# A change to a kernel

A Trainium2 kernel in raw Bass. Each change is traced through the code before it is run; then its result is given, and at the end why.

## The inputs

From the reference program:

~~~python
D_MODEL = 1024
BATCH = 1
SEQ = 256
DEPTH = 1
N_MEM = 256
SB_HEADS = 8
SB_HEAD_DIM = 64
SB_WIDTH = SB_HEADS * SB_HEAD_DIM
ML_HEADS = 4
ML_HEAD_DIM = 128
ML_WIDTH = ML_HEADS * ML_HEAD_DIM
ML_CONV = 4
ML_CHUNK = 128
XA_HEADS = 4
XA_HEAD_DIM = 128
XA_WIDTH = XA_HEADS * XA_HEAD_DIM
N_BRANCH = 3
D_FF = 2816
FF_CONV = 3
Q_BLOCK = 128
EPS = 1e-6
IN_SIZES = (SB_WIDTH, SB_WIDTH, SB_WIDTH, ML_WIDTH, ML_WIDTH, ML_WIDTH, ML_WIDTH,
            ML_HEADS, ML_HEADS, XA_WIDTH, N_BRANCH * D_MODEL)
IN_TOTAL = sum(IN_SIZES)
DEPTH_2 = 2
MEM_LEN = 256
HG_HEADS = 8
HG_KDIM = 128
HG_VDIM = 128
HG_QK_W = HG_HEADS * HG_KDIM
HG_WIDTH = HG_HEADS * HG_VDIM
HG_CHUNK = 64
MLA_HEADS = 8
MLA_NOPE = 64
MLA_ROPE = 32
MLA_VDIM = 64
MLA_WIDTH = MLA_HEADS * MLA_VDIM
MLA_Q_RANK = 256
MLA_KV_RANK = 128
ROPE_THETA = 10000.0
MEM_HEADS = 4
MEM_HDIM = 128
MEM_WIDTH = MEM_HEADS * MEM_HDIM
MIX_WIDTH = HG_WIDTH + MLA_WIDTH + MEM_WIDTH
IN_WIDTH = sum(IN_SIZES_2)
RMS_EPS = 1e-6
def setup_inputs(seed=0):
    out = dict(first_inputs(seed))
    for name, value in second_inputs(seed + 1).items():
        if name != "x":
            out[name + "_2"] = value
    return out
def setup_inputs(seed=0):
    import zlib
    import numpy as np
    out = dict(_drawn_inputs(seed))
    spreads = {}
    factors = {'g_mix': 3.499,
     'ml_conv_b': 8.0,
     'ml_b_i': 64.0,
     'ml_g_out': 8.0,
     'g_mem': 8.0,
     'xa_g_q': 8.0,
     'xa_g_k': 8.0,
     'g_ffn': 3.784,
     'ff_conv_b': 7.596,
     'mem_2': 6.149,
     'hgrn_lb_logits_2': 4.042,
     'hgrn_out_norm_2': 8.0,
     'mla_q_norm_2': 8.0,
     'mla_kv_norm_2': 8.0,
     'w_mla_uq_2': 4.52,
     'w_mla_uk_2': 5.019,
     'w_mla_uv_2': 2.892,
     'w_mem_k_2': 6.875,
     'w_mem_v_2': 5.94}
    for name, (base, spread) in spreads.items():
        noise = np.random.default_rng([zlib.crc32(name.encode()), seed]).standard_normal(out[name].shape)
        drawn = base * np.exp(spread * noise) if base else spread * noise
        out[name] = __import__('jax').numpy.asarray(drawn.astype(out[name].dtype))
    for name, factor in factors.items():
        out[name] = (out[name] * factor).astype(out[name].dtype)
    return out
~~~

## The kernel

This version passes the check below. Parts that the changes do not touch are left out, as marked.

~~~python
import contextlib
import math
import numpy as np
import concourse.bass as bass
from concourse import mybir
F32 = mybir.dt.float32
F32R = mybir.dt.float32r
U32 = mybir.dt.uint32
I32 = mybir.dt.int32
ALU = mybir.AluOpType
ACT = mybir.ActivationFunctionType
AX = mybir.AxisListType
P = 128
SEQ, DM = 256, 1024
NB = SEQ // P
KT = DM // P
# ... lines 17 to 23 left out
FT = D_FF // P
HG_H, HG_D = 8, 128
# ... lines 26 to 29 left out
HALVES = (64, 32, 16, 8, 4, 2, 1)
# ... lines 31 to 70 left out
CONST, CONST_AT, TREE = constants()
# ... lines 72 to 79 left out
def block1_groups(a):
# ... lines 81 to 87 left out
    groups = [("xak", wide(a["w_mem_kv"][0], 0)), ("xav", wide(a["w_mem_kv"][0], 512))]
# ... lines 89 to 102 left out
    for c in range(2):
        groups.append((f"down{c}", wide(a["w_down"][0], c * 512, rows=D_FF)))
    return groups
def layer_groups(a, L):
# ... lines 107 to 114 left out
    hg = {f"{name}{c}": wide(w, o[name] + c * 512) for name in ("hgq", "hgf", "hgi", "hgg") for c in range(2)}
    groups = [("memq", wide(w, o["memq"])), ("memg", wide(w, o["memg"])),
              ("ckv", wide(w, o["ckv"], Q_RANK + KV_RANK + ROPE)), ("mlag", wide(w, o["mlag"]))]
    groups += [(f"memout{c}", wide(out, c * 512, row=1536, rows=512)) for c in range(2)]
# ... lines 119 to 125 stand in the diff
    if L + 1 < LAYERS:
        groups += [("memk", wide(a["w_mem_k_2"][L + 1], 0)), ("memv", wide(a["w_mem_v_2"][L + 1], 0))]
    return groups
FEATURE_MAJOR = ("sbq", "sbk", "mlq", "mlk", "up", "memk", "memq", "memg", "mlag", "hgf", "hgq", "hgg")
N1, N2 = 38, 24
SLOTS = 4
SPLIT = 6
class Signals:
    def __init__(self, new):
        self.consts = new("consts")
        self.ident_in = new("ident_in")
# ... lines 137 to 139 left out
        self.x_in = new("x_in")
        self.tree_in = new("tree_in")
        self.mem2_ok = new("mem2_ok")
        self.mem_in = new("mem_in")
# ... lines 144 to 151 left out
        self.act_chain = new("act_chain")
# ... lines 153 to 231 left out
        self.hg_u = new("hg_u")
# ... lines 233 to 245 left out
        self.hg_w = new("hg_w")
# ... lines 247 to 250 left out
        self.hg_r = new("hg_r")
        self.hg_y = new("hg_y")
# ... lines 253 to 261 left out
def stack_kernel(nc, a, out):
    groups = [((None, name), ps) for name, ps in block1_groups(a)]
    for L in range(LAYERS):
# ... lines 265 to 284 left out
    with ctx:
# ... lines 286 to 290 left out
        act_hi = sb("act_hi", [P, KT, SEQ], F32R)
        act_lo = sb("act_lo", [P, KT, SEQ], F32R)
        y_hi = sb("y_hi", [P, FT, SEQ], F32R)
        y_lo = sb("y_lo", [P, FT, SEQ], F32R)
        tree = sb("tree_r", [P, NB, 1 + len(HALVES), P], F32R)
        X = sb("X", [P, NB, DM])
        const = sb("const", [P, CONST.shape[1]])
# ... lines 298 to 301 left out
        cur = sb("cur", [P, 4 + 2 * KT])
# ... lines 303 to 306 left out
        epsb = sb("epsb", [P, 2])
        posi = sb("posi", [P, NB], I32)
        turns = sb("turns", [P, NB * ROPE // 2], I32)
        arena = sb("arena", [P, 16384])
# ... lines 311 to 333 left out
        w_loaded = [ctx.enter_context(nc.semaphore(f"w_loaded{i}")) for i in range(SLOTS)]
# ... lines 335 to 337 left out
            def link(ins):
                count[0] += 1
                ins.then_inc(sem, 1)
                eng.wait_ge(sem, count[0])
# ... lines 342 to 344 left out
        def out_of(name, L):
            g = place[L, name]
            return evac[g % 2], g // 2 + 1
        def bank(name, L=None):
            return proj[place[L, name] % 2][:, :, :]
        def tiles(name, L=None):
            return bank(name, L).rearrange("p b (j t) -> p (b j) t", t=SEQ)
        def stage(n, L):
            return s.mixed, n if L is None else STAGES1 + STAGES2 * L + n
        def pieces_until(name, L):
            return min(number[L, name][-1] + SPLIT, len(pieces))
        def ahead_of(name, L, n):
            return min(number[L, name][n] + SPLIT, len(pieces))
        MEM = ar(4096, NB, DM)
# ... lines 359 to 383 left out
        HF, HT, HX, HU = (ar(n * 2048, 8, SEQ) for n in range(4))
        AT, AC = ar(0, HG_H, TRI), ar(3072, 16, 32)
        HZ = [ar(4096 + n * 2048, 4, 2, SEQ) for n in range(2)]
        HQT, HKT, HV, HGT = ar(14336, 8, SEQ), ar(10240, 8, SEQ), ar(12288, NB, DM), ar(8192, 8, SEQ)
        LNG, LNB = ar(12288, DM), ar(13312, DM)
        LF_hi = y_hi[:, 0:8, :].rearrange("p k t -> p (k t)").rearrange("p (b d) -> p b d", b=NB)
        LF_lo = y_lo[:, 0:8, :].rearrange("p k t -> p (k t)").rearrange("p (b d) -> p b d", b=NB)
        C_hi, C_lo = y_hi[:, 8:11, :], y_lo[:, 8:11, :]
        MEM_hi, MEM_lo = y_hi[:, 14:22, :], y_lo[:, 14:22, :]
        STG8, STG44, STG10, STG16 = arena[0:8, 14336:15360], arena[0:44, 15360:15872], arena[0:10, 15872:16000], arena[0:16, 16000:16128]
        TREE_IN = ar(12288, 2048)
        def halves(mul, u, i):
            l = 4 * (u % 2) + i
            half = P if l == 0 else HALVES[l - 1]
            heads = slice(u // 2 * 2, u // 2 * 2 + 2)
            z = HZ[u % 2][:, i, :, :].rearrange("p h t -> p (h t)").rearrange("p (n s x) -> p n s x", s=2, x=half)
            k, q = HKT[:, heads, :], HQT[:, heads, :]
            kq = bass.AP(tensor=k.tensor, offset=k.offset, ap=[k.ap[0], [2 * half, SEQ // half], [q.offset - k.offset + half, 2], [1, half]])
            return mul(z, z, kq, ALU.mult)
        def pair_of(v, p):
            return v[:, 2 * p:2 * p + 2, :]
        def both(v, b_step, n):
            return bass.AP(tensor=v.tensor, offset=v.offset, ap=[v.ap[0], [TRI, 2], [b_step, 2], [1, n]])
# ... lines 407 to 416 stand in the diff
                view = raw[c % SLOTS][:, 0:k * n].rearrange("p (k c) -> p k c", c=n)
                for src, _, cols, shift in loads:
                    sp.dma_start(view[:, :, shift:shift + cols], src).then_inc(w_loaded[c % SLOTS], 16)
            sp.wait_ge(s.ln_x, LAYERS)
            sp.dma_start(out[0, 0:P], X[:, 0, :]).then_inc(s.out_done, 16)
            sp.wait_ge(*stage(STAGES2, LAYERS - 1))
            sp.dma_start(out[0, P:SEQ], X[:, 1, :]).then_inc(s.out_done, 16)
# ... lines 424 to 430 stand in the diff
            pool.dma_start(gout[:, :], a["ml_g_out"].rearrange("l h d -> l (h d)").to_broadcast([P, 512])).then_inc(s.rows_in, 16)
            for b in range(NB):
# ... lines 433 to 436 left out
            for L in range(LAYERS):
                if L + 1 < LAYERS:
                    pool.wait_ge(*(stage(8, None) if L == 0 else stage(STAGES2, L - 1)))
# ... lines 440 to 446 left out
        def _(pe):
            mm = nc.tensor.matmul
            def project(name, L, hi, lo, tile0=0, ready=None, part=None, half=None):
                g, ps, at = place[L, name], shape[L, name], number[L, name]
                begin_at, end_at = part or (0, len(ps))
                if g >= 2 and begin_at == 0:
                    pe.wait_ge(evac[g % 2], g // 2)
                o_feature, o_token = tiles(name, L), bank(name, L)
                total = sum(piece_dims(loads)[0] for loads in ps)
                seen = sum(piece_dims(loads)[0] for loads in ps[:begin_at])
                k0 = tile0 + seen
                for n in range(begin_at, end_at):
                    loads = ps[n]
                    slot = at[n] % SPLIT
                    pe.wait_ge(s.w_lo, at[n] + 1)
                    k, cols = piece_dims(loads)
                    if ready is not None:
                        ready(seen + k)
                    wh = whi[slot][:, 0:k * cols].rearrange("p (k c) -> p k c", c=cols)
                    wl = wlo[slot][:, 0:k * cols].rearrange("p (k c) -> p k c", c=cols)
                    last = None
                    if name.rstrip("0123456789") in FEATURE_MAJOR:
                        for j in range(cols // P):
                            o = o_feature[:, j, :]
                            for i in range(k):
                                begin, end = seen + i == 0, seen + i == total - 1
                                wc = slice(j * P, (j + 1) * P)
                                mm(o, wh[:, i, wc], hi[:, k0 + i, :], start=begin and j % 2 == 0, stop=False, skip_group_check=True)
                                mm(o, wh[:, i, wc], lo[:, k0 + i, :], start=False, stop=False, skip_group_check=True)
                                last = mm(o, wl[:, i, wc], hi[:, k0 + i, :], start=False, stop=end, skip_group_check=True)
                    else:
                        for b in range(NB):
                            o = o_token[:, b, 0:cols]
                            tb = slice(b * P, (b + 1) * P)
                            for i in range(k):
                                begin, end = seen + i == 0, seen + i == total - 1
                                mm(o, hi[:, k0 + i, tb], wh[:, i, :], start=begin, stop=False)
                                mm(o, hi[:, k0 + i, tb], wl[:, i, :], start=False, stop=False)
                                last = mm(o, lo[:, k0 + i, tb], wh[:, i, :], start=False, stop=end)
                            if half is not None and n == len(ps) - 1 and b == 0:
                                last.then_inc(half, 1)
                    last.then_inc(s.w_used, 1)
                    k0 += k
                    seen += k
# ... lines 491 to 521 left out
            pe.wait_ge(s.ident_in, 16)
# ... lines 523 to 526 left out
            pe.wait_ge(*stage(1, None))
            pe.wait_ge(s.mem_in, 32)
            turn(KT, lambda k, b: MEM[:, b, k * P:(k + 1) * P])
            project("xak", None, MEM_hi, MEM_lo, ready=lambda k: pe.wait_ge(s.mem_lo, k))
            pe.wait_ge(*stage(2, None))
# ... lines 532 to 534 left out
            pe.wait_ge(*stage(3, None))
# ... lines 536 to 558 left out
            for grp, more in enumerate((("mlq", "mlk"), ("mlv", "mlo"))):
                if grp:
                    pe.wait_ge(s.sb_yl, 1)
                else:
                    pe.wait_ge(*stage(4, None))
# ... lines 564 to 584 left out
            pe.wait_ge(*stage(5, None))
# ... lines 586 to 623 left out
            pe.wait_ge(*stage(6, None))
# ... lines 625 to 636 left out
            pe.wait_ge(*stage(7, None))
# ... lines 638 to 642 left out
            pe.wait_ge(*stage(8, None))
            for c in range(FT // 2):
                project(f"up{c}", None, act_hi, act_lo)
            project("down0", None, y_hi, y_lo, ready=lambda k: pe.wait_ge(s.ff_l, (k + 1) // 2))
            project("down1", None, y_hi, y_lo, part=(0, 5))
            def layer(L):
# ... lines 649 to 659 left out
                else:
                    pe.wait_ge(*stage(STAGES2, L - 1))
# ... lines 662 to 664 left out
                pe.wait_ge(*stage(1, L))
# ... lines 666 to 675 left out
                pe.wait_ge(*stage(2, L))
# ... lines 677 to 681 left out
                pe.wait_ge(*stage(3, L))
# ... lines 683 to 701 left out
                project("hgf1", L, act_hi, act_lo)
# ... lines 703 to 713 left out
                    last.then_inc(s.mla_pt, 1)
                pe.wait_ge(s.mla_tk, 8 * L + 8)
# ... lines 716 to 736 stand in the diff
                    for b in range(NB):
                        for j in range(4):
# ... lines 739 to 745 stand in the diff
                        pe.wait_ge(s.hg_ll, 4 * L + (4 if u else 2))
                    for i in range(4):
# ... lines 748 to 783 left out
                def pair_bank(p):
                    return bank(f"hgo{p}", L) if p < 3 else mix[:, 0:2, :]
                def outputs(p):
# ... lines 787 to 792 left out
                    for hd in range(2):
                        h = 2 * p + hd
                        o = pair_bank(p)[:, 0, hd * SEQ:(hd + 1) * SEQ]
                        mm(o, HV[:, 0, h * P:(h + 1) * P], AT[:, h, 0:SEQ], start=True, stop=False)
                        last = mm(o[:, P:SEQ], HV[:, 1, h * P:(h + 1) * P], AT[:, h, SEQ:TRI], start=False, stop=True)
                    last.then_inc(s.hg_o, 1)
                def squares(p):
                    pe.wait_ge(s.hg_sq, 4 * L + p + 1)
                    mm(pair_bank(p)[:, 1, :], ones, pair_of(HKT, p), start=True, stop=True).then_inc(s.hg_ss, 1)
                def y_ready(k):
                    pe.wait_ge(s.hg_yl, 4 * L + k // 2)
                decays(0)
                for u in range(UNITS):
# ... lines 806 to 820 stand in the diff
                project("hgout0", L, y_hi, y_lo, ready=y_ready, part=(0, 1))
                squares(3)
                project("hgout0", L, y_hi, y_lo, ready=y_ready, part=(1, 3))
                project("hgout1", L, y_hi, y_lo, part=(0, 3))
                project("hgout0", L, y_hi, y_lo, ready=y_ready, part=(3, 4))
                project("hgout1", L, y_hi, y_lo, part=(3, 4), half=s.tok_half)
# ... lines 827 to 831 left out
        def _(act):
            fn = nc.scalar.activation
            split = [0]
            def split_until(n):
                while split[0] < n:
                    c = split[0]
                    act.wait_ge(w_loaded[c % SLOTS], loaded[c])
                    if c >= SPLIT:
                        act.wait_ge(s.w_used, c - SPLIT + 1)
                    w = dims[c][0] * dims[c][1]
                    fn(whi[c % SPLIT][:, 0:w], raw[c % SLOTS][:, 0:w], ACT.Copy).then_inc(s.w_hi, 1)
                    split[0] += 1
            def leave(name, L, dst, func=ACT.Copy):
                split_until(pieces_until(name, L))
                act.wait_ge(*done(name, L))
                if name.rstrip("0123456789") in FEATURE_MAJOR:
                    src = tiles(name, L)
                else:
                    src = bank(name, L)[:, :, 0:piece_dims(shape[L, name][0])[1]]
                fn(dst, src, func).then_inc(out_of(name, L)[0], 1)
# ... lines 852 to 859 left out
            def turned(what, L, n, dst, scale, at=0):
# ... lines 861 to 863 left out
                for k in range(at, at + n):
                    if k % 2 == 0:
                        act.wait_ge(s.tr_done, banks + k // 2 + 1)
                    fn(dst[:, k, :], mix[:, k // 2, (k % 2) * SEQ:(k % 2 + 1) * SEQ], ACT.Copy, scale=scale(k)).then_inc(s.tr_hi, 1)
            def attend_exp(i, PB, scale):
                for h in range(4):
                    act.wait_ge(s.at_m, 4 * i + h + 1)
                    for b in range(NB):
                        n = 2 * h + b
                        fn(PB[:, n, :], mix[:, h, b * SEQ:(b + 1) * SEQ], ACT.Exp, bias=stat[:, 80 + n:81 + n], scale=scale,
# ... lines 874 to 878 left out
            def attend_out(i, PB, y0, gated):
                for n in range(2):
                    if gated:
                        act.wait_ge(s.at_g, 2 * (i - 1) + n + 1)
                        src = PB[:, 2 * n:2 * n + 2, :]
                    else:
                        act.wait_ge(s.at_y, 2 * i + n + 1)
                        src = mix[:, n, :].rearrange("p (h t) -> p h t", h=2)
                    fn(y_hi[:, y0 + 2 * n:y0 + 2 * n + 2, :], src, ACT.Copy).then_inc(s.at_yh, 1)
# ... lines 888 to 895 stand in the diff
            act.dma_start(STG44[:, 0:384].rearrange("j (t p) -> j t p", p=P),
                           a["ff_conv_w"][0].rearrange("t (j p) -> j t p", p=P)).then_inc(s.params, 16)
            act.dma_start(STG44[:, 384:512], a["ff_conv_b"][0].rearrange("(j p) -> j p", p=P)).then_inc(s.params, 16)
            act.dma_start(STG10[0:1, :], a["xa_g_q"]).then_inc(s.params, 16)
            act.dma_start(STG10[1:2, :], a["xa_g_k"]).then_inc(s.params, 16)
            act.dma_start(STG10[2:4, :], a["hgrn_out_norm_2"]).then_inc(s.params, 16)
# ... lines 902 to 921 stand in the diff
                act.wait_ge(s.norm_r, 1)
                act.wait_ge(*done(name, None))
                for b in range(NB):
                    last = fn(dst[:, b, :], bank(name)[:, b, :], ACT.Copy, scale=FIRST_R[:, b:b + 1])
# ... lines 926 to 933 left out
            link(fn(stat[:, 112:128], LBX, ACT.Abs))
            link(fn(stat[:, 112:128], stat[:, 112:128], ACT.Exp, scale=-1.0))
            fn(stat[:, 112:128], stat[:, 112:128], ACT.Ln, bias=1.0).then_inc(s.lb_b, 1)
# ... lines 937 to 942 left out
            for j in range(8):
                if j % 2 == 0:
                    act.wait_ge(s.xa_t, j // 2 + 1)
                fn(QKT[:, j, :], mix[:, j // 2, (j % 2) * SEQ:(j % 2 + 1) * SEQ], ACT.Copy, scale=cols3[:, j // 4:j // 4 + 1]).then_inc(s.xa_tk, 1)
# ... lines 947 to 951 left out
            act.wait_ge(*stage(4, None))
            for grp in range(2):
# ... lines 954 to 957 left out
                fn(SBA, z, ACT.Abs, scale=SB_D ** -0.5).then_inc(s.sb_a, 1)
                act.wait_ge(s.sb_a, grp + 1)
                link(fn(SBA, SBA, ACT.Exp, scale=-1.0))
                fn(SBA, SBA, ACT.Ln, bias=1.0).then_inc(s.sb_l, 1)
# ... lines 962 to 966 left out
                fn(SBA, SBB, ACT.Exp, scale=SB_D ** -0.5).then_inc(s.sb_x, 1)
# ... lines 968 to 972 left out
                fn(y_hi[:, 4 + 2 * grp:6 + 2 * grp, :], mix[:, 0, :].rearrange("p (j t) -> p j t", t=SEQ), ACT.Copy).then_inc(s.sb_yh, 1)
# ... lines 974 to 979 left out
            fn(l8, l8, ACT.Ln, bias=1.0).then_inc(s.ml_ln, 1)
# ... lines 981 to 986 left out
            fn(ROWS[3][0:4, :], ROWS[2][0:4, :], ACT.Exp, scale=-1.0).then_inc(s.ml_em, 1)
            act.wait_ge(s.ml_conv, 1)
            fn(CV, CV, ACT.Silu).then_inc(s.ml_qk, 1)
            gate(0, 1)
            act.wait_ge(s.ml_d, 1)
            fn(MLD, MLD, ACT.Exp).then_inc(s.ml_de, 1)
# ... lines 993 to 999 left out
            act.wait_ge(*stage(6, None))
# ... lines 1001 to 1017 left out
            def hidden_gate(c):
                act.wait_ge(*out_of(f"up{c}", None))
                fn(FU[c % 2][:, 2:4, :], FU[c % 2][:, 2:4, :], ACT.Silu).then_inc(s.ff_s, 1)
            def hidden_upper(c):
                act.wait_ge(s.ff_m, c + 1)
                fn(y_hi[:, 2 * c:2 * c + 2, :], FG[c % 2], ACT.Copy).then_inc(s.ff_h, 1)
# ... lines 1024 to 1040 left out
            def layer(L):
# ... lines 1042 to 1065 left out
                fn(stat[:, 68:72], stat[:, 68:72], ACT.Exp, scale=-0.5).then_inc(s.ck_ss, 1)
# ... lines 1067 to 1082 left out
                def below_one(half):
                    h = slice(4 * half, 4 * half + 4)
                    act.wait_ge(*out_of(f"hgf{half}", L))
# ... lines 1086 to 1097 left out
                def latent_out(grp):
                    act.wait_ge(s.mla_g, 2 * L + grp + 1)
                    fn(y_hi[:, 8 + 2 * grp:10 + 2 * grp, :], LY, ACT.Copy).then_inc(s.mla_yh, 1)
                for n, dst in enumerate((LQT, LKT)):
                    for pr in range(4):
                        act.wait_ge(s.mla_t, 8 * L + 4 * n + pr + 1)
                        fn(dst[0:QK_D, 2 * pr:2 * pr + 2, :], mix[0:QK_D, pr, :].rearrange("p (h t) -> p h t", h=2), ACT.Copy).then_inc(s.mla_tk, 1)
                below_one(0)
                leave("hgf1", L, HF[:, 4:8, :])
                link(below_one(1))
                shares(0)
                split_until(ahead_of("hgq1", L, 2))
                fn(HT, HT, ACT.Ln, bias=1.0).then_inc(s.hg_l, 1)
                shares_turned(0)
# ... lines 1112 to 1135 stand in the diff
                        fn(LF_hi[:, b, half * 512:half * 512 + 512], mix[:, 2 * half + b, :], ACT.Copy).then_inc(s.hg_lh, 1)
                def keys(b, e):
                    act.wait_ge(s.hg_n, L + 1)
                    for j in range(b, e):
                        fn(HKT[:, j, :], HKT[:, j, :], ACT.Exp, bias=cur[:, 12 + j:13 + j]).then_inc(s.hg_x, 1)
                def weights(u):
                    if u >= 2:
                        act.wait_ge(s.hg_pr, 8 * L + u - 1)
                    for i in range(4):
                        act.wait_ge(s.hg_d, 32 * L + 4 * u + i + 1)
                        fn(HZ[u % 2][:, :, i // 2, (i % 2) * P:(i % 2 + 1) * P], mix[:, i % 2, :].rearrange("p (l t) -> p l t", l=4), ACT.Exp).then_inc(s.hg_e, 1)
                def pair_bank(p):
                    return bank(f"hgo{p}", L) if p < 3 else mix[:, 0:2, :]
                def square(p):
                    act.wait_ge(s.hg_o, 4 * L + p + 1)
                    fn(pair_of(HKT, p), pair_bank(p)[:, 0, :].rearrange("p (h t) -> p h t", h=2), ACT.Square).then_inc(s.hg_sq, 1)
                def sums(p):
                    act.wait_ge(s.hg_ss, 4 * L + p + 1)
                    act.wait_ge(s.hg_w, 4 * L + p + 1)
                    fn(pair_of(HKT, p), pair_bank(p)[:, 1, :].rearrange("p (h t) -> p h t", h=2), ACT.Copy).then_inc(out_of(f"hgo{p}", L)[0], 1)
# ... lines 1156 to 1197 stand in the diff
                act.wait_ge(s.ln_v, L + 1)
                fn(stat[:, 76:78], stat[:, 72:76].rearrange("p (b m) -> p b m", m=2)[:, :, 1], ACT.Sqrt, bias=epsb[:, 1:2]).then_inc(s.ln_r, 1)
                if L + 1 < LAYERS:
                    leave("memk", L, MKT)
# ... lines 1202 to 1204 left out
        def _(dve):
            tt, ts, stt = nc.vector.tensor_tensor, nc.vector.tensor_scalar, nc.vector.scalar_tensor_tensor
            copy = nc.vector.tensor_copy
            split = [0]
            def split_until(n):
                while split[0] < n:
                    c = split[0]
                    w = dims[c][0] * dims[c][1]
                    dve.wait_ge(s.w_hi, c + 1)
                    tt(wlo[c % SPLIT][:, 0:w], raw[c % SLOTS][:, 0:w], f32(whi[c % SPLIT][:, 0:w]), ALU.subtract).then_inc(s.w_lo, 1)
                    split[0] += 1
# ... lines 1216 to 1220 left out
            def turned(what, L, n, hi, lo, scale, at=0, each=None):
# ... lines 1222 to 1224 left out
                for k in range(at, at + n):
                    if k % 2 == 0:
                        dve.wait_ge(s.tr_hi, ntiles + min(k + 2, at + n))
                    src = mix[:, k // 2, (k % 2) * SEQ:(k % 2 + 1) * SEQ]
# ... lines 1229 to 1235 left out
            def attend_shares(i, PB, scale):
                for h in range(4):
# ... lines 1238 to 1240 left out
                    ts(m, m, scale, None, ALU.mult).then_inc(s.at_m, 1)
# ... lines 1242 to 1246 left out
            def attend_out(i, PB, y0, gate):
                for n in range(2):
                    hs = slice(2 * n, 2 * n + 2)
                    src = mix[:, n, :].rearrange("p (h t) -> p h t", h=2)
                    if gate is not None:
                        dve.wait_ge(s.at_y, 2 * i + n + 1)
                        tt(PB[:, hs, :], src, gate[:, hs, :], ALU.mult).then_inc(s.at_g, 1)
                        src = PB[:, hs, :]
                    dve.wait_ge(s.at_yh, 2 * i + n + 1)
                    y = slice(y0 + 2 * n, y0 + 2 * n + 2)
                    last = tt(y_lo[:, y, :], src, f32(y_hi[:, y, :]), ALU.subtract)
                return last
            def add_to_x(name, L):
# ... lines 1260 to 1262 left out
                x = X[:, :, c * 512:(c + 1) * 512]
                tt(x, bank(name, L), x, ALU.add).then_inc(out_of(name, L)[0], 1)
            link = links(dve, s.dve_chain)
            nc.vector.memset(epsb[:, 0:1], EPS)
            nc.vector.memset(epsb[:, 1:2], LN_EPS).then_inc(s.eps_ok, 1)
            dve.wait_ge(s.par_t, 1)
            copy(cols1[:, 0:3, :].rearrange("p v k -> p (v k)"), mix[:, 0, 0:24]).then_inc(s.mixed, 1)
            dve.wait_ge(*stage(1, None))
            split_until(1)
# ... lines 1272 to 1278 stand in the diff
            turned("h", None, KT, act_hi, act_lo, lambda k: cols1[:, 0, k:k + 1]).then_inc(s.mixed, 1)
            split_until(pieces_until("xav", None))
# ... lines 1281 to 1286 left out
            dve.wait_ge(s.consts, 16)
# ... lines 1288 to 1290 left out
            nc.vector.memset(cur[:, 4:12], NEG)
            nc.vector.memset(cur[:, 12:20], 0.0)
            copy(cur[:, 0:1], cols3[:, 2:3])
            copy(cur[:, 1:3], cols3[:, 4:6])
# ... lines 1295 to 1322 left out
            nc.vector.tensor_reduce(stat[:, 0:16], QK_SQ, AX.X, ALU.add).then_inc(s.xa_ss, 1)
# ... lines 1324 to 1379 left out
            src, dst = 0, 1
            for n in range(8):
# ... lines 1382 to 1384 left out
                src, dst = dst, src
# ... lines 1386 to 1425 left out
            nc.vector.tensor_reduce(stat[:, 48:56], MLSQ, AX.X, ALU.add).then_inc(s.ml_ss, 1)
# ... lines 1427 to 1432 left out
            turned("ml", None, 4, y_hi[:, 8:12, :], y_lo[:, 8:12, :], None).then_inc(s.mixed, 1)
# ... lines 1434 to 1453 left out
            def hidden_lower(c):
                dve.wait_ge(s.ff_h, c + 1)
                y = slice(2 * c, 2 * c + 2)
                tt(y_lo[:, y, :], FG[c % 2], f32(y_hi[:, y, :]), ALU.subtract).then_inc(s.ff_l, 1)
# ... lines 1458 to 1476 left out
            def layer(L):
# ... lines 1478 to 1493 left out
                ts(X[:, :, :], X[:, :, :], ALPHA, None, ALU.mult).then_inc(s.mixed, 1)
# ... lines 1495 to 1511 left out
                turned("c", L, 3, C_hi, C_lo, lambda k: cur[:, 1 + k:2 + k]).then_inc(s.mixed, 1)
# ... lines 1513 to 1542 left out
                def maxima(grp):
# ... lines 1544 to 1546 left out
                    nc.vector.tensor_reduce(stat[:, 84:88], LS[:, :, P:TRI], AX.X, ALU.max, negate=True).then_inc(s.mla_m, 1)
# ... lines 1548 to 1552 left out
                def latent_out(grp, signal):
                    dve.wait_ge(s.mla_y, 2 * L + grp + 1)
                    y, two = slice(8 + 2 * grp, 10 + 2 * grp), slice(2 * grp, 2 * grp + 2)
# ... lines 1556 to 1559 left out
                    tt(y_lo[:, y, :], LY, f32(y_hi[:, y, :]), ALU.subtract).then_inc(signal, 1)
                maxima(0)
                shares(0)
                split_until(ahead_of("hgq1", L, 2))
                dve.wait_ge(*out_of("hgf0", L))
                dve.wait_ge(*out_of("hgf1", L))
                dve.wait_ge(s.hg_l, L + 1)
# ... lines 1567 to 1597 stand in the diff
                        dve.wait_ge(s.hg_x, 8 * L + u + 2)
                    for i in range(4):
                        last = halves(tt, u, i)
                    last.then_inc(s.hg_z, 1)
                def keep(u):
                    dve.wait_ge(s.hg_pr, 8 * L + u + 1)
                    pair = u // 2
                    heads = slice(2 * pair, 2 * pair + 2)
                    ac = AC[:, 4 * pair:4 * pair + 4, :]
                    def masked(l, src):
                        return nc.vector.copy_predicated(ac, over(level[:, l - 3, :], 4), src.rearrange("p (n t) -> p n t", n=4))
                    if u % 2 == 0:
                        copy(AT[:, heads, P:SEQ], mix[:, 2, 0:SEQ].rearrange("p (h t) -> p h t", h=2))
                        copy(both(AT[0:64, heads, 64:P], SEQ, 64), mix[0:64, 2, SEQ:512].rearrange("p (h b t) -> p h b t", h=2, b=2))
                        for n in range(2):
                            rows = slice(64 * n, 64 * n + 32)
# ... lines 1614 to 1620 left out
                def diagonal(p):
                    heads = slice(2 * p, 2 * p + 2)
                    dve.wait_ge(s.hg_cp, 8 * L + 2 * p + 2)
                    for j in range(4):
                        rows = slice(32 * j, 32 * j + 32)
                        last = copy(both(AT[rows, heads, 32 * j:32 * j + 32], SEQ, 32), AC[rows, 4 * p:4 * p + 4, :].rearrange("p (h b) t -> p h b t", b=2))
                    last.then_inc(s.hg_at, 1)
                def gated(p):
                    dve.wait_ge(s.hg_sq, 4 * L + p + 1)
# ... lines 1630 to 1643 stand in the diff
                for u in range(UNITS):
                    factors(u)
                    if u == 1:
                        dve.wait_ge(s.hg_zero, L + 1)
                    if u:
                        keep(u - 1)
# ... lines 1650 to 1670 stand in the diff
                gated(3)
                scaled(2)
                lower(2)
                split_until(ahead_of("hgout0", L, 0))
# ... lines 1675 to 1679 left out
                for b in range(NB):
                    nc.vector.bn_stats(st[:, b, 0, :], X[:, b, 0:512])
                copy(cur[:, 0:1], cols3[:, 3:4])
                copy(cur[:, 1:3], cols3[:, 6:8])
                copy(cur[:, 3:4], cols3[:, 9:10])
                copy(cur[:, 4:20], lb[:, 2:4, :].rearrange("p v k -> p (v k)"))
# ... lines 1686 to 1704 left out
                for b in range(NB):
                    x = X[:, b, :]
                    link(stt(x, x, stat[:, 72 + 2 * b:73 + 2 * b], LNG, ALU.subtract, ALU.mult))
                    stt(x, x, stat[:, 76 + b:77 + b], LNB, ALU.mult, ALU.add).then_inc(s.mixed if b else s.ln_x, 1)
# ... lines 1709 to 1729 left out
~~~

## The check

Each version is built for the chip and then run in the instruction-level simulator with its race detector on. The run must end, and the outputs must be finite and agree with the reference within bounds. A version can fail by a data race, a semaphore race, a deadlock, NaN or inf, wrong values, a read of memory that it has not written, or a refusal by the build. The simulator fills memory that was never written with NaN and refuses most reads of bytes that still belong to an earlier tile.

## Change 1, to the kernel above

~~~diff
--- before.py
+++ after.py
@@ -119,7 +119,7 @@
     groups += [("hgq0", hg["hgq0"]),
                ("uqa", [piece(a["w_mla_uq_2"][L], 0, 2, 0, 512)]), ("uqb", [piece(a["w_mla_uq_2"][L], 0, 2, 512, 256)]),
                ("uk", [piece(a["w_mla_uk_2"][L], 0, 1, 0, 512)]), ("uv", [piece(a["w_mla_uv_2"][L], 0, 1, 0, 512)])]
-    groups += [(name, hg[name]) for name in ("hgf0", "hgf1", "hgq1", "hgg0", "hgg1", "hgi0", "hgi1")]
+    groups += [(name, hg[name]) for name in ("hgf0", "hgf1", "hgq1", "hgi0", "hgi1", "hgg0", "hgg1")]
     mlaout = [wide(out, c * 512, row=1024, rows=512) for c in range(2)]
     groups += [("hgo0", []), ("mlaout0", mlaout[0]), ("hgo1", []), ("mlaout1", mlaout[1]), ("hgo2", [])]
     groups += [(f"hgout{c}", wide(out, c * 512)) for c in range(2)]
@@ -407,10 +407,12 @@
         block = ctx.enter_context(nc.Block())
         @block.sync
         def _(sp):
+            sp.dma_start(const[:, 0:P], a["const"][:, 0:P]).then_inc(s.ident_in, 16)
+            for b in range(NB):
+                sp.dma_start(MEM[:, b, :], a["mem"][0, b * P:(b + 1) * P]).then_inc(s.mem_in, 16)
             for c, loads in enumerate(pieces):
-                if c == 1:
-                    for b in range(NB):
-                        sp.dma_start(MEM[:, b, :], a["mem"][0, b * P:(b + 1) * P]).then_inc(s.mem_in, 16)
+                if c == SLOTS:
+                    sp.dma_start(X[:, :, :], a["x"][0].rearrange("(b p) d -> p b d", p=P)).then_inc(s.x_in, 16)
                 if c >= SLOTS:
                     sp.wait_ge(s.w_lo, c - SLOTS + 1)
                 k, n = dims[c]
@@ -424,7 +426,7 @@
             sp.wait_ge(s.out_done, 32)
         @block.gpsimd
         def _(pool):
-            pool.wait_ge(s.mem_in, 32)
+            pool.wait_ge(s.x_in, 16)
             pool.dma_start(TREE_IN[:, :], a["tree"]).then_inc(s.tree_in, 16)
             pool.dma_start(rowbias[:, 0:4], a["ml_b_i"].to_broadcast([P, 4])).then_inc(s.rows_in, 16)
             pool.dma_start(rowbias[:, 4:8], a["ml_b_f"].to_broadcast([P, 4])).then_inc(s.rows_in, 16)
@@ -716,21 +718,21 @@
                 scores(0)
                 project("hgq1", L, act_hi, act_lo)
                 turn_shares(0)
-                project("hgg0", L, act_hi, act_lo, part=(0, 1))
+                project("hgi0", L, act_hi, act_lo, part=(0, 1))
                 pe.wait_ge(s.mla_ptk, 2 * L + 1)
                 pe.wait_ge(*out_of("uv", L))
                 values(LV, LPT, range(0, 4)).then_inc(s.mla_y, 1)
-                project("hgg0", L, act_hi, act_lo, part=(1, 2))
+                project("hgi0", L, act_hi, act_lo, part=(1, 2))
                 pe.wait_ge(s.mla_yl, L + 1)
                 scores(1)
-                project("hgg0", L, act_hi, act_lo, part=(2, 4))
-                project("hgg1", L, act_hi, act_lo, part=(0, 2))
+                project("hgi0", L, act_hi, act_lo, part=(2, 4))
+                project("hgi1", L, act_hi, act_lo, part=(0, 2))
                 turn_shares(1)
-                project("hgg1", L, act_hi, act_lo, part=(2, 3))
+                project("hgi1", L, act_hi, act_lo, part=(2, 3))
                 pe.wait_ge(s.mla_ptk, 2 * L + 2)
                 values(LV, LPT, range(4, 8)).then_inc(s.mla_y, 1)
-                project("hgg1", L, act_hi, act_lo, part=(3, 4))
-                project("hgi0", L, act_hi, act_lo, part=(0, 3))
+                project("hgi1", L, act_hi, act_lo, part=(3, 4))
+                project("hgg0", L, act_hi, act_lo, part=(0, 3))
                 pe.wait_ge(*stage(4, L))
                 for half in range(2):
                     pe.wait_ge(s.hg_f, 2 * L + half + 1)
@@ -739,7 +741,7 @@
                             last = nc.tensor.transpose(mix[:, 2 * half + b, j * P:(j + 1) * P], HF[:, 4 * half + j, b * P:(b + 1) * P], ident)
                     last.then_inc(s.hg_lt, 1)
                     if half == 0:
-                        project("hgi0", L, act_hi, act_lo, part=(3, 4))
+                        project("hgg0", L, act_hi, act_lo, part=(3, 4))
                 def decays(u):
                     pair, four = u // 2, u % 2
                     if u % 4 == 0:
@@ -806,15 +808,16 @@
                     if u + 1 < UNITS:
                         decays(u + 1)
                     if u < 4:
-                        project("hgi1", L, act_hi, act_lo, part=(u, u + 1))
+                        project("hgg1", L, act_hi, act_lo, part=(u, u + 1))
                     elif u < 6:
                         project("mlaout0", L, y_hi, y_lo, 8, part=(u - 4, u - 3))
                     if u in (4, 6):
                         squares(u // 2 - 2)
                     if u in (3, 5, 7):
                         outputs(u // 2 - 1)
+                    if u == 7:
+                        project("mlaout1", L, y_hi, y_lo, 8, part=(0, 1))
                     products(u)
-                project("mlaout1", L, y_hi, y_lo, 8, part=(0, 1))
                 squares(2)
                 project("mlaout1", L, y_hi, y_lo, 8, part=(1, 2))
                 outputs(3)
@@ -888,8 +891,6 @@
             link = links(act, s.act_chain)
             for v, src in enumerate((a["g_mix"][0], a["g_mem"][0], a["g_ffn"][0])):
                 act.dma_start(STG8[:, v * P:(v + 1) * P], src.rearrange("(j p) -> j p", p=P)).then_inc(s.gains_in, 16)
-            act.dma_start(const[:, 0:P], a["const"][:, 0:P]).then_inc(s.ident_in, 16)
-            act.dma_start(X[:, :, :], a["x"][0].rearrange("(b p) d -> p b d", p=P)).then_inc(s.x_in, 16)
             act.dma_start(STG8[:, 384:896].rearrange("j (t p) -> j t p", p=P),
                            a["ml_conv_w"][0].rearrange("t (j p) -> j t p", p=P)).then_inc(s.params, 16)
             act.dma_start(STG8[:, 896:1024], a["ml_conv_b"][0].rearrange("(j p) -> j p", p=P)).then_inc(s.params, 16)
@@ -902,20 +903,22 @@
             act.dma_start(STG10[4:8, :], a["mla_q_norm_2"].rearrange("l (j p) -> (l j) p", p=P)).then_inc(s.params, 16)
             act.dma_start(STG10[8:10, :], a["mla_kv_norm_2"]).then_inc(s.params, 16)
             act.dma_start(STG16[:, :], a["hgrn_lb_logits_2"].rearrange("l (j p) -> (l j) p", p=P)).then_inc(s.params, 16)
-            act.dma_start(const[:, P:], a["const"][:, P:]).then_inc(s.consts, 16)
             act.wait_ge(s.eps_ok, 1)
             split_until(1)
             act.wait_ge(*stage(1, None))
             turned("mem", None, KT, MEM_hi, lambda k: cols1[:, 1, k:k + 1])
-            split_until(SPLIT)
+            split_until(2)
             FIRST_SS, FIRST_R = stat[:, 232:236], stat[:, 236:240]
             for b in range(NB):
                 last = fn(XN[:, b, :], MEM[:, b, :], ACT.Square, accum_out=FIRST_SS[:, b:b + 1])
             link(last)
+            split_until(SLOTS)
             act.wait_ge(s.x_in, 16)
+            act.dma_start(const[:, P:], a["const"][:, P:]).then_inc(s.consts, 16)
             for b in range(NB):
                 last = fn(XN[:, b, :], X[:, b, :], ACT.Square, accum_out=FIRST_SS[:, 2 + b:3 + b])
             link(last)
+            split_until(SLOTS + 1)
             rsqrt(FIRST_R, FIRST_SS, DM, EPS, None).then_inc(s.norm_r, 1)
             def leave_mem(name, dst):
                 split_until(pieces_until(name, None))
@@ -1112,24 +1115,23 @@
                 nc.scalar.preload_act_table(ACT.Exp)
                 leave("hgq1", L, HQT[:, 4:8, :])
                 latent_out(0)
-                split_until(ahead_of("hgg0", L, 1))
+                split_until(ahead_of("hgi0", L, 1))
                 shares(1)
-                leave("hgg0", L, HGT[:, 0:4, :], ACT.Silu)
+                split_until(ahead_of("hgi1", L, 0))
                 shares_turned(1)
-                split_until(ahead_of("hgg1", L, 2))
+                split_until(ahead_of("hgi1", L, 2))
                 latent_out(1)
                 act.wait_ge(*stage(4, L))
-                act.wait_ge(s.hg_u, L + 1)
+                leave("hgi0", L, HV[:, :, 0:512])
                 quarter = [slice(0, 4), slice(4, 8)]
-                for h in quarter:
-                    last = fn(HX[:, h, :], HU[:, h, :], ACT.Abs)
-                link(last)
-                leave("hgg1", L, HGT[:, 4:8, :], ACT.Silu)
-                for h in quarter:
+                for n, h in enumerate(quarter):
+                    act.wait_ge(s.hg_u, 2 * L + n + 1)
                     last = fn(HX[:, h, :], HX[:, h, :], ACT.Exp, scale=-1.0)
                 link(last)
                 for h in quarter:
                     fn(HX[:, h, :], HX[:, h, :], ACT.Ln, bias=1.0).then_inc(s.hg_v, 1)
+                nc.scalar.preload_act_table(ACT.Exp)
+                leave("hgi1", L, HV[:, :, 512:1024])
                 def log_forget(half):
                     act.wait_ge(s.hg_lt, 2 * L + half + 1)
                     for b in range(NB):
@@ -1156,42 +1158,51 @@
                 def rounded(p):
                     act.wait_ge(s.hg_y, 4 * L + p + 1)
                     fn(pair_of(y_hi, p), pair_of(HQT, p), ACT.Copy).then_inc(s.hg_yh, 1)
-                split_until(ahead_of("hgi0", L, 1))
+                def logs(dst, src):
+                    return fn(dst, src, ACT.Ln, bias=epsb[:, 0:1], scale=1.0 / HG_D)
+                def roots(dst):
+                    return fn(dst, dst, ACT.Exp, scale=-0.5)
+                split_until(ahead_of("hgg0", L, 1))
                 keys(0, 2)
                 log_forget(0)
-                split_until(ahead_of("hgi0", L, 2))
+                split_until(ahead_of("hgg0", L, 2))
                 log_forget(1)
                 weights(0)
-                keys(2, 8)
-                leave("hgi0", L, HV[:, :, 0:512])
                 for u in range(UNITS):
                     if u + 1 < UNITS:
                         weights(u + 1)
                     if u < 3:
-                        split_until(ahead_of("hgi1", L, u))
+                        split_until(ahead_of("hgg1", L, u))
+                        keys(2 * u + 2, 2 * u + 4)
                     elif u == 3:
-                        leave("hgi1", L, HV[:, :, 512:1024])
+                        leave("hgg0", L, HGT[:, 0:4, :], ACT.Silu)
+                        leave("hgg1", L, HGT[:, 4:8, :], ACT.Silu)
+                        nc.scalar.preload_act_table(ACT.Exp)
                     elif u < 6:
                         split_until(ahead_of("mlaout0", L, u - 4))
                     if u in (4, 6):
                         sums(u // 2 - 2)
+                    if u == 6:
+                        act.wait_ge(*out_of("hgo1", L))
+                        link(logs(HKT[:, 0:4, :], HKT[:, 0:4, :]))
+                        roots(HKT[:, 0:4, :]).then_inc(s.hg_r, 2)
                     if u in (3, 5, 7):
                         square(u // 2 - 1)
-                root = lambda dst, src: fn(dst, src, ACT.Sqrt, bias=epsb[:, 0:1], scale=1.0 / HG_D)
-                act.wait_ge(*out_of("hgo1", L))
-                root(HKT[:, 0:4, :], HKT[:, 0:4, :]).then_inc(s.hg_r, 2)
                 split_until(ahead_of("mlaout1", L, 0))
                 act.wait_ge(s.hg_ss, 4 * L + 3)
                 act.wait_ge(s.hg_w, 4 * L + 3)
-                root(pair_of(HKT, 2), pair_bank(2)[:, 1, :].rearrange("p (h t) -> p h t", h=2)).then_inc(out_of("hgo2", L)[0], 1)
+                logs(pair_of(HKT, 2), pair_bank(2)[:, 1, :].rearrange("p (h t) -> p h t", h=2)).then_inc(out_of("hgo2", L)[0], 1)
+                act.wait_ge(*out_of("hgo2", L))
+                roots(pair_of(HKT, 2)).then_inc(s.hg_r, 1)
                 rounded(0)
                 rounded(1)
+                square(3)
                 split_until(ahead_of("mlaout1", L, 1))
-                square(3)
                 rounded(2)
                 split_until(ahead_of("hgout0", L, 0))
                 act.wait_ge(s.hg_ss, 4 * L + 4)
-                root(pair_of(HKT, 3), pair_bank(3)[:, 1, :].rearrange("p (h t) -> p h t", h=2)).then_inc(s.hg_r, 1)
+                link(logs(pair_of(HKT, 3), pair_bank(3)[:, 1, :].rearrange("p (h t) -> p h t", h=2)))
+                roots(pair_of(HKT, 3)).then_inc(s.hg_r, 1)
                 rounded(3)
                 for name in ("hgout0", "hgout1"):
                     split_until(pieces_until(name, L))
@@ -1272,7 +1283,7 @@
             turned("mem", None, KT, MEM_hi, MEM_lo, lambda k: cols1[:, 1, k:k + 1], each=s.mem_lo)
             dve.wait_ge(s.mem_lo, KT)
             nc.vector.memset(stat[:, 240:241], 0.0).then_inc(s.mixed, 1)
-            split_until(SPLIT)
+            split_until(SLOTS + 1)
             dve.wait_ge(s.x_in, 16)
             norm(0, X, 238)
             split_until(pieces_until("xak", None))
@@ -1567,31 +1578,33 @@
                 link(stt(HT, HF, 0.0, HT, ALU.min, ALU.subtract))
                 split_until(ahead_of("hgq1", L, 3))
                 latent_out(0, s.mla_yl)
-                split_until(ahead_of("hgg0", L, 1))
+                split_until(ahead_of("hgi0", L, 1))
                 maxima(1)
                 for j in range(HG_H):
                     last = ts(HU[:, j, :], HF[:, j, :], -1.0, cur[:, 4 + j:5 + j], ALU.mult, ALU.add)
-                last.then_inc(s.hg_u, 1)
+                link(last)
                 shares(1)
-                split_until(ahead_of("hgg0", L, 3))
-                split_until(ahead_of("hgg1", L, 1))
+                split_until(ahead_of("hgi1", L, 0))
                 latent_out(1, s.mixed)
+                dve.wait_ge(*stage(4, L))
+                for half in range(2):
+                    h = slice(4 * half, 4 * half + 4)
+                    stt(HX[:, h, :], HU[:, h, :], -1.0, HU[:, h, :], ALU.mult, ALU.max).then_inc(s.hg_u, 1)
                 tt(HKT, HT, HF, ALU.subtract).then_inc(s.hg_n, 1)
                 dve.wait_ge(s.hg_n, L + 1)
-                dve.wait_ge(s.hg_u, L + 1)
-                split_until(ahead_of("hgg1", L, 3))
+                split_until(ahead_of("hgi1", L, 2))
                 for half in range(2):
                     h = slice(4 * half, 4 * half + 4)
                     dve.wait_ge(s.hg_v, 2 * L + half + 1)
                     link(stt(HU[:, h, :], HU[:, h, :], 0.0, HX[:, h, :], ALU.max, ALU.add))
                     tt(HF[:, h, :], HT[:, h, :], HU[:, h, :], ALU.add).then_inc(s.hg_f, 1)
-                split_until(ahead_of("hgi0", L, 1))
+                split_until(ahead_of("hgg0", L, 1))
                 for n in range(4):
                     half, b = n // 2, n % 2
                     dve.wait_ge(s.hg_lh, 4 * L + n + 1)
                     cols = slice(half * 512, half * 512 + 512)
                     tt(LF_lo[:, b, cols], mix[:, n, :], f32(LF_hi[:, b, cols]), ALU.subtract).then_inc(s.hg_ll, 1)
-                split_until(ahead_of("hgi0", L, 2))
+                split_until(ahead_of("hgg0", L, 2))
                 def factors(u):
                     dve.wait_ge(s.hg_e, 32 * L + 4 * u + 4)
                     if u % 2 == 0:
@@ -1630,14 +1643,9 @@
                     o = bank(f"hgo{p}", L)[:, 0, :] if p < 3 else mix[:, 0, :]
                     tt(pair_of(HQT, p), o.rearrange("p (h t) -> p h t", h=2), pair_of(HGT, p), ALU.mult).then_inc(s.hg_w, 1)
                 def scaled(p):
-                    if p == 2:
-                        dve.wait_ge(*out_of("hgo2", L))
-                    else:
-                        dve.wait_ge(s.hg_r, 3 * L + (3 if p == 3 else 2))
+                    dve.wait_ge(s.hg_r, 4 * L + max(p + 1, 2))
                     dve.wait_ge(s.hg_w, 4 * L + p + 1)
-                    r = pair_of(HKT, p)
-                    link(nc.vector.reciprocal(r, r))
-                    stt(pair_of(HQT, p), pair_of(HQT, p), cur[:, 0:1], r, ALU.mult, ALU.mult).then_inc(s.hg_y, 1)
+                    stt(pair_of(HQT, p), pair_of(HQT, p), cur[:, 0:1], pair_of(HKT, p), ALU.mult, ALU.mult).then_inc(s.hg_y, 1)
                 def lower(p):
                     dve.wait_ge(s.hg_yh, 4 * L + p + 1)
                     tt(pair_of(y_lo, p), pair_of(HQT, p), f32(pair_of(y_hi, p)), ALU.subtract).then_inc(s.hg_yl, 1)
@@ -1650,21 +1658,22 @@
                     if u in (2, 4, 6):
                         diagonal(u // 2 - 1)
                     if u < 4:
-                        split_until(ahead_of("hgi1", L, u))
+                        split_until(ahead_of("hgg1", L, u))
                     elif u < 6:
                         split_until(ahead_of("mlaout0", L, u - 4))
                     elif u == 6:
                         add_to_x("mlaout0", L)
-                    if u in (3, 5, 7):
-                        if u == 3:
-                            dve.wait_ge(*out_of("hgg0", L))
-                            dve.wait_ge(*out_of("hgg1", L))
+                    if u == 4:
+                        dve.wait_ge(*out_of("hgg0", L))
+                        dve.wait_ge(*out_of("hgg1", L))
+                        gated(0)
+                    if u in (5, 7):
                         gated(u // 2 - 1)
                 keep(UNITS - 1)
                 diagonal(3)
-                split_until(ahead_of("mlaout1", L, 0))
                 scaled(0)
                 scaled(1)
+                split_until(ahead_of("mlaout1", L, 0))
                 lower(0)
                 add_to_x("mlaout1", L)
                 lower(1)
~~~

### Trace

1. Inventory, in diff order.
- `layer_groups`: hgi0/hgi1 and hgg0/hgg1 exchange places, so their banks, piece numbers and `evac` counts exchange too.
- SP: ident and `mem` loads go first; X is issued at `c == SLOTS`.
- Pool: its first wait becomes `x_in`.
- PE: hgi is projected during the latent attention, then hgg; mlaout1 piece 0 goes ahead of `products(7)`.
- ACT start: two DMAs removed, `const[:, P:]` issued later, splits regrouped.
- ACT layer: HV is written early and HGT late, Abs is removed, `keys` is spread, and `logs`/`roots` replace Sqrt.
- DVE: first split is SLOTS+1; |HU| is written to HX, `hg_u` counts 2 per layer, `hg_r` counts 4, reciprocal is dropped, `gated(0)` moves to u=4.

2. Start-up: can SP, ACT and DVE block one another? SP issues pieces 0..3, then X without a wait, then waits `w_lo >= 1` for piece 4. DVE's `split_until(1)` gives that, fed by ACT's `split_until(1)`. ACT splits to 2, then 4, waits `x_in`, then splits to 5. DVE's `split_until(SLOTS + 1)` needs `w_hi` 5, which ACT raises with no wait on `w_used`, since 4 < SPLIT. PE's xak then gets its pieces. The chain has no cycle.

3. Are the moved loads still waited for? PE has `pe.wait_ge(s.ident_in, 16)` and `pe.wait_ge(s.mem_in, 32)`; DVE has `dve.wait_ge(s.consts, 16)`. Each semaphore keeps its full increment: 16, two of 16, and 16. The Trainium skill's DMA page says only the full count means all data landed, and these waits use it. TREE_IN is arena 12288..14336 and MEM is 4096..6144, so Pool's changed wait exposes no overlap. Consumers of `const` in omitted lines cannot be inspected.

4. Bank rotation. The order is hgf1, hgq1, hgi0, hgi1, hgg0, hgg1, hgo0, mlaout0. `project` waits `evac[g % 2] >= g // 2`, so hgi0 needs hgf1 out, hgi1 needs hgq1, hgg0 needs hgi0, hgg1 needs hgi1. PE reaches hgg0 after `values(range(4, 8))`. ACT leaves hgi0 after `stage(4, L)`, raised by DVE's `latent_out(1, s.mixed)` from those values. PE has already issued them, so no circle. hgi1 leaves after the two Ln calls, which need DVE's `hg_u`.

5. Piece supply. Let hgi1 start at piece a. ACT's `ahead_of("hgi1", L, 0)` splits through a+5, the last needing `w_used >= a`: all of hgi0, which PE runs before `turn_shares(1)`. Its next split ends at a+7 and needs a+2, supplied by part (0,2). DVE reaches a+5 before `latent_out(1)`, while PE needs a..a+2 before those values and a+3 after. Then `ahead_of("hgi1", L, 2)` yields hgg0 pieces 0..3 before PE needs `hg_f`. The supply holds.

6. Does early HV writing hit live latent data? HV is 12288..14336. ACT writes it only after stage 4. PE's latent reads precede `mla_y`, and DVE's last latent read precedes the stage 4 increment. The aliases left out here can therefore be finished, and HF, HT, HX, HU, HKT, HGT and HQT lie elsewhere.

7. HX and HU. DVE's last HU write is followed by `link(last)`, then DVE waits stage 4 before writing HX (4096..6144). `HU * -1 max HU` is the absolute value. ACT waits 2L+1 and 2L+2; two instructions raise exactly those. It exponentiates HX, links, and takes Ln with `hg_v` per half. DVE overwrites HU only after `hg_v`. For L=0 the counts are 1, 2; for L=1 they are 3, 4. The dropped `dve.wait_ge(s.hg_u, L + 1)` is covered by the link.

8. Keys. `keys(0, 2)` gives `hg_x` 2. At u=0, 1, 2 ACT adds heads 2–3, 4–5, 6–7. DVE's factors 2, 4, 6 wait 8L+4, 8L+6, 8L+8. ACT at u=1 runs `weights(2)`, needing `hg_pr` 1 from `products(0)`, which depends only on `factors(0)`. No factor needs a key placed behind its own result.

9. Can late HGT stall u=3 or be read early? PE runs `decays(4)`, hgg1 part (3,4), then `outputs(0)`. ACT runs `weights(4)`, leaves hgg0 and hgg1, then `square(0)`. Both projections precede the output. DVE's `gated(0)` at u=4 waits on both evacuations and on `hg_sq`. ACT's `sums(0)` at u=4 needs `hg_w`, which DVE raises after `keep(3)`; ACT has supplied `weights(4)` and the mlaout0 split already. No cycle appears.

10. hgo0 now reuses hgg0's bank instead of hgi0's. Does `outputs(0)` wait for the new occupant? Its waits, lines 787–792, are left out. A wait built from hgo0's group number would follow the new order; one naming hgi would not. The printed lines show no conflict, but this stays the weakest spot.

11. mlaout1 at u=7. PE waits for mlaout0's evacuation, which DVE performs at u=6 after `factors(6)` and `keep(5)`; neither needs `products(7)`. The piece's `w_lo` was produced by `ahead_of("hgg1", L, 1)`. `outputs(2)` precedes it, and hgo1 leaves through `sums(1)` at ACT u=6, after PE's `squares(1)` at u=6 and DVE's `gated(1)` at u=5. That closes.

12. Roots. `exp(-0.5 * ln(ss/128 + eps))` is the reciprocal square root, so dropping the reciprocal is right. The first `roots` adds 2, pair 2 adds 1, pair 3 adds 1: waits 4L+2, 4L+2, 4L+3, 4L+4 match. ACT links before reading its own Ln output, and for pair 2 waits `out_of("hgo2", L)`, which that Ln raises. HKT pairs 0–1 are rewritten at u=6 while `factors` reads heads 6–7.

13. Tail. `square(3)` precedes ACT's mlaout1 split; PE's `outputs(3)` needs only mlaout1's two pieces, already supplied, and `diagonal(3)`. DVE's `scaled(0)` and `scaled(1)` need `hg_r` from u=6. `rounded(0)` then frees `lower(0)`, and `add_to_x("mlaout1")` releases hgout0's bank; `squares(3)`, `gated(3)`, `scaled(2)`, `rounded(2)` follow in order. Pair 3's Ln reads mix bank 1 while `gated(3)` reads bank 0, so no bank collision of the kind the Trainium skill's PSUM page describes.

14. Weighing. No printed line yields a certain fault. Ranked first among doubts is the unseen bank wait in `outputs(0)`, a possible race; omitted readers of `const` come next. The riskiest visible access is DVE's new HX write, closed by `dve.wait_ge(*stage(4, L))` and the per-half `hg_u` waits. The forecast is a pass.

Verdict before the run: it passes the check (chance of passing: 80 in 100).

### Result

The version passed the check. It also gave the right result on a Trainium2 chip.

## Why change 1 passed

A near version failed with a data race:

~~~text
RaceCondition: Single-core race (core 0)
READ(arena) without proper synchronization with prior op WRITE(arena) which is Activation instruction #565, but this READ is only synchronized with Activation instructions through #562.
Prior Instruction I-9589 : ACT Activation wait:S[hg_w]>=2 out=[dt.float32@arena_set+10752:[[16384, 128], [1, 512]]] in=[dt.float32@proj0_set+512:[[1024, 128], [1, 512]], 0, 1, 0] func=ActivationFunctionType.Copy  update:S[evacuated0]++1
[cut]
~~~

From that version to this one:

~~~diff
--- before.py
+++ after.py
@@ -1184,4 +1184,5 @@
                         sums(u // 2 - 2)
                     if u == 6:
+                        act.wait_ge(*out_of("hgo1", L))
                         link(logs(HKT[:, 0:4, :], HKT[:, 0:4, :]))
                         roots(HKT[:, 0:4, :]).then_inc(s.hg_r, 2)
~~~

The place most easily broken is ACT's iteration u == 6. There `sums(1)` copies the sum of squares into `pair_of(HKT, 1)` and raises `out_of("hgo1", L)`. The next ACT instruction, `logs(HKT[:, 0:4, :], HKT[:, 0:4, :])`, reads those bytes. The line `act.wait_ge(*out_of("hgo1", L))` between them makes ACT wait for its own copy to complete.

The near version lacks exactly that line. Its message names the prior write: an ACT Copy out of proj0 to arena+10752, waiting `hg_w` >= 2 and raising evacuated0. HKT is `ar(10240, 8, SEQ)`, and pair 1 starts 2 × 256 = 512 later, at 10752; `hg_w` >= 2 is p = 1 in layer 0. So the write is `sums(1)`. The reader is not printed; likely it is the `logs` call, since the added wait precedes it.

The rule comes from the message: issue order on ACT does not synchronise a read with an earlier ACT write. The Trainium skill's VectorE page agrees, measuring stale same-engine reads on trn2, a ScalarE accumulator case included. The near version on a chip: not run.

The other ACT hand-overs into `roots` have their own waits: `link` after `logs` for pairs 0–1 and 3, and `out_of("hgo2", L)` for pair 2.

The trace in hindsight. No step weighs the deciding hand-over. Step 12 checks the link after Ln and the hgo2 wait, but omits the hgo1 wait before the first `logs`; step 14 therefore ranks the HX write as riskiest.

Step 13 is imprecise in "square(3) precedes ACT's mlaout1 split": `split_until(ahead_of("mlaout1", L, 0))` comes earlier; only the second mlaout1 split follows `square(3)`. It is false in "needs only mlaout1's two pieces": `squares(2)`, with its wait `hg_sq` >= 4L+3, stands before `outputs(3)` on PE.

Step 8's "depends only on `factors(0)`" is false: PE also runs `decays(1)` and the first piece of hgg1, with their waits, before `products(0)`. Step 1 is false that the banks exchange: each of the four groups moves by two places, so `place[L, name] % 2` keeps its bank. Its "first split is SLOTS+1" overlooks DVE's earlier `split_until(1)`. Step 6's alias closing rests on left-out lines. The pass settles the open doubts of steps 3 and 10, unseen `const` readers and the bank wait in `outputs(0)`, for this version.

To carry over. When a ScalarE step is rewritten to read, in place, what an earlier ScalarE instruction wrote, find the semaphore wait between that write and the first read, not only the waits between the new instructions themselves.
